# A change to a kernel

A Trainium2 kernel in raw Bass. Each change is traced through the code before it is run; then its result is given, and at the end why.

## The inputs

From the reference program:

~~~python
D_MODEL = 1024
BATCH = 1
SEQ = 256
DEPTH = 1
EPS = 1e-6
CONV_WIDTH = 4
N_BRANCHES = 3
GMLP_WIDTH = D_MODEL
GMLP_GROUPS = 8
GMLP_GROUP_DIM = GMLP_WIDTH // GMLP_GROUPS
GMLP_CHUNK = 128
LRU_WIDTH = D_MODEL
LRU_HEADS = 8
LRU_HEAD_DIM = LRU_WIDTH // LRU_HEADS
LRU_C = 8.0
SSD_WIDTH = D_MODEL
SSD_HEAD_DIM = 64
SSD_HEADS = SSD_WIDTH // SSD_HEAD_DIM
SSD_GROUPS = 4
SSD_HEADS_PER_GROUP = SSD_HEADS // SSD_GROUPS
SSD_STATE = 128
SSD_CHUNK = 128
SSD_CONV_DIM = SSD_WIDTH + 2 * SSD_GROUPS * SSD_STATE
MLP_HIDDEN = 4 * D_MODEL
GMLP_IN = 2 * GMLP_WIDTH
LRU_IN = 2 * LRU_WIDTH
SSD_IN = SSD_WIDTH + SSD_CONV_DIM + SSD_HEADS
GATE_IN = N_BRANCHES * D_MODEL
D_IN = GMLP_IN + LRU_IN + SSD_IN + GATE_IN
SPLIT_POINTS = (GMLP_IN,
                GMLP_IN + LRU_IN,
                GMLP_IN + LRU_IN + SSD_WIDTH,
                GMLP_IN + LRU_IN + SSD_WIDTH + SSD_CONV_DIM,
                GMLP_IN + LRU_IN + SSD_IN)
HEAD_DIM = 64
ATT_HEADS = 8
D_FF = 2816
def setup_inputs(seed=0):
    out = dict(first_inputs(seed))
    for name, value in second_inputs(seed + 1).items():
        if name != "x":
            out[name + "_2"] = value
    return out
def setup_inputs(seed=0):
    import zlib
    import numpy as np
    out = dict(_drawn_inputs(seed))
    spreads = {}
    factors = {'lru_b_r': 8.0,
     'lru_b_i': 6.653,
     'rwkv_w2_2': 2.798,
     'rwkv_k_k_2': 2.768,
     'rwkv_lnx_w_2': 3.679,
     'rwkv_lnx_b_2': 22.2,
     'ffn2_post_g_2': 3.543,
     'attn_out_g_2': 2.824,
     'rwkv_r_k_2': 2.892}
    for name, (base, spread) in spreads.items():
        noise = np.random.default_rng([zlib.crc32(name.encode()), seed]).standard_normal(out[name].shape)
        drawn = base * np.exp(spread * noise) if base else spread * noise
        out[name] = __import__('jax').numpy.asarray(drawn.astype(out[name].dtype))
    for name, factor in factors.items():
        out[name] = (out[name] * factor).astype(out[name].dtype)
    return out
~~~

## The kernel

This version passes the check below. Parts that the changes do not touch are left out, as marked.

~~~python
from contextlib import ExitStack
import numpy as np
import concourse.bass as bass
from concourse import mybir
F32 = mybir.dt.float32
F32R = mybir.dt.float32r
BF16 = mybir.dt.bfloat16
ALU = mybir.AluOpType
ACT = mybir.ActivationFunctionType
AX_X = mybir.AxisListType.X
P = 128
T = 256
D = 1024
KB = D // P
CH = 128
NCH = T // CH
RING = 4
WRING = 6
# ... lines 19 to 21 left out
SSD_HEADS = 16
# ... lines 23 to 25 left out
HD = 64
# ... lines 27 to 32 left out
RWKV_ORDER = (12, 13, 14, 4, 5, 6, 7, 0, 1, 2, 3, 8, 9, 10, 11)
# ... lines 34 to 63 left out
        self.segs, self.mixed, self.tiles, self.rings, self.before = {}, {}, [], [], []
        self.last, self.turn = {}, 0
# ... lines 66 to 69 left out
        self.last[ring] = len(self.rings)
# ... lines 71 to 78 left out
        self.last, self.turn = {}, 1
# ... lines 80 to 145 left out
    return bass.ds(i * size, size)
class Steps:
    def __init__(self, eng, sem):
        self.eng, self.sem, self.n = eng, sem, 0
    def do(self, ins):
        ins.then_inc(self.sem, 1)
        self.n += 1
    def settle(self, back=0):
        self.eng.wait_ge(self.sem, self.n - back)
# ... lines 155 to 161 stand in the diff
    "hid_t hid_hi acc_done tok_ev tok_sq tok_sd diag turned op_hi inv_h inv_wide scale_read mean_h x_scaled "
    "x_final "
    "rope_in att_in masks_in padded us_in lora_in lora_mm lora_sig g_ev kk_norm kd_in "
    "l_ex decay_exp bonus_in bonus_mm rope_mm rope_ev "
    "vt_tr vt_ev s_mm s_ev s_red s_exp p_tr p_ev o_mm o_ev o_sq o_sqrt o_fin o_tr "
    "v_tok_mm v_tok_ev kka cb_made cbaq_made y_att_ev prod_mm nt_ev nt_in qb_ev ac_ev qc_ev ct_ev bt_ev "
    "tt_first u_mm u_ev t_ev tt_mm tt_ev bonus_ev y_taken "
    "x_mm x_ev sa_mm sa_ev yy_mm ss_mm ss_ev y_sq y_sqrt y_norm y_fm y_inner out_done"
).split()
def allocate(nc, ctx):
# ... lines 172 to 183 left out
    k.tri = sb("tri", [P, P])
# ... lines 185 to 197 left out
    k.arena = sb("arena", [P, arena_floats + 6 * KB * T])
    k.operand = {}
    for n, name in enumerate(("A", "B0", "B1")):
        off = arena_at + 4 * (arena_floats + 2 * n * KB * T)
        k.operand[name] = [
            nc.alloc_sbuf_tensor_at(f"operand_{name}_{part}", [P, KB, T], F32R, offset=off + 4 * h * KB * T)
            for h, part in enumerate(("hi", "lo"))]
    k.slots = [ctx.enter_context(nc.psum_tensor(f"product{i}", [P, 512], F32)) for i in range(RING)]
    k.bank = [ctx.enter_context(nc.psum_tensor(f"bank{i}", [P, 512], F32)) for i in range(4)]
    k.conv_bank = [k.bank[0], k.bank[1], k.bank[3]]
    k.decay_bank = k.bank[0:2] + k.slots[0:2]
# ... lines 209 to 218 left out
    k.before = k.plan.before
# ... lines 220 to 237 left out
    def region(start, blocks, width=T):
        return k.arena[:, start:start + blocks * width].rearrange("p (b t) -> p b t", b=blocks)
    pad = T + 3
    k.xbc_pad = region(0, 16, pad)
    k.xdt = region(0, NCH, D)
    k.xdec = k.arena[:, 2048:3072]
    k.state = k.arena[:, 3072:4096]
    k.gm_sq = region(0, 8)
    k.xc = region(4144, 16)
    k.z = region(8240, 8)
    k.v = region(10288, 8)
    k.u = region(12336, 8)
# ... lines 250 to 264 stand in the diff
    k.wi = region(1024, 8, P)
    k.gws = region(20528, 8, P)
    k.bs = region(21552, 8, P)
    k.xb = k.z
    k.r = region(4144, 8)
    k.i = region(4144 + 2048, 8)
    k.a = region(0, 8)
    k.t = region(2048, 8)
    k.sq0 = k.v
    k.sq = k.g
    k.f_tok = k.arena[:, 8240:10288].rearrange("p (m n) -> p m n", m=2)
    k.x_tok = k.arena[:, 12336:14384].rearrange("p (m n) -> p m n", m=2)
# ... lines 277 to 291 left out
    k.reset = k.arena[:, 10784:11808]
# ... lines 293 to 299 left out
    k.cbaq = k.arena[:, tail + 4096:tail + 12288].rearrange("p (w d b t) -> p w d b t", w=4, d=2, b=AB)
    k.att_v = region(tail, NCH, 512)
    k.att_s = region(tail + 1024, 2, 512)
    k.att_p = region(tail + 2048, 2, 512)
    k.att_o = region(tail + 3072, NCH, 512)
    k.att_mask = region(22048, 2)
    units = lambda start: region(start, 8, RC)
    k.vtok = k.arena[:, 4096:5120].rearrange("p (c b v) -> p c b v", b=AB, c=NRC)
    k.masks = k.arena[:, 5120:6144]
# ... lines 309 to 313 left out
    k.xs, k.sa, k.st = units(0), units(512), units(2048)
    k.ysq = k.arena[:, 2560:3072].rearrange("p (c b v) -> p c b v", b=AB, c=2)
    k.ytok = k.pre[:].rearrange("p c (b v) -> p c b v", b=AB)
    k.lora = k.arena[:, tail + 10240:tail + 11776].rearrange("p (w n) -> p w n", w=3)
# ... lines 318 to 321 left out
class Small:
    def __init__(self, k):
# ... lines 324 to 332 left out
        self.ln = s[:, 288:328]
        self.sp = s[:, 328:368]
        self.ea = s[:, 368:384]
        self.adt = s[:, 384:416]
        self.acs = s[:, 416:448]
        self.dz = s[:, 448:464]
        self.ds = s[:, 464:480]
        self.dtb = s[:, 480:496]
        self.alog = s[:, 496:512]
# ... lines 342 to 347 stand in the diff
        self.inv = s[:, 568:570]
        self.inv_sq = s[:, 570:572]
        self.half_gain = s[:, 576:592]
def sync_program(k, sp, a, out):
    sp.dma_start(k.x[:, 0:4, :], a["x"][:, 0:4, :]).then_inc(k.s["x_in"], 16)
    for t, (dram, index, w) in enumerate(k.plan.tiles):
        slot = t % WRING
        if t == 1:
            sp.dma_start(k.x[:, 4:8, :], a["x"][:, 4:8, :]).then_inc(k.s["x_half"], 16)
# ... lines 357 to 359 left out
    for part in range(4):
        b2 = slice(2 * part, 2 * part + 2)
        sp.wait_ge(k.s["out_done"], part + 1)
        sp.dma_start(out[:, b2, :], k.x[:, b2, :]).then_inc(k.s["x_in"], 16)
    sp.wait_ge(k.s["x_in"], 96)
def gpsimd_program(k, pool):
    def low_parts(first, last):
        for t in range(first, last):
            slot, w = t % WRING, k.widths[t]
            pool.wait_ge(k.s["hi_ready"], t + 1)
            for part in (slice(0, w // 2), slice(w // 2, w)):
                last = k.nc.gpsimd.tensor_tensor(k.wlo[:, slot, part], k.raw[:, slot, part],
                                                 k.whi[:, slot, part].bitcast(F32), ALU.subtract)
# ... lines 373 to 383 left out
def block_product(k, ps, slot, op, b, blocks):
    n = slice(b * P, (b + 1) * P)
    mm, w_hi, w_lo = k.nc.tensor.matmul, k.whi[:, slot, n], k.wlo[:, slot, n]
    mm(ps, w_hi, op.hi[:, b, :], start=b == 0, stop=False)
    mm(ps, w_hi, op.lo[:, b, :], start=False, stop=False)
    return mm(ps, w_lo, op.hi[:, b, :], start=False, stop=b == blocks - 1)
# ... lines 390 to 406 left out
        last = block_product(k, k.product[n][:, 0:T], t % WRING, op, b, kt)
    last.then_inc(k.s["tiles_used"], 1)
def dense(k, pe, name, after=None, between=None):
# ... lines 410 to 423 left out
def token_product(k, pe, t, op, j, n, order, ready=None):
    mm, slot, b = k.nc.tensor.matmul, t % WRING, j % KB
# ... lines 426 to 430 left out
    for m, half in order:
        tok = slice(m * P, (m + 1) * P)
        hi, lo = op.hi[:, b, tok], op.lo[:, b, tok]
        ps, cols = k.bank[2 * m + half][:], slice(512 * half, 512 * half + 512)
        mm(ps, hi, k.whi[:, slot, cols], start=j == 0, stop=False)
        mm(ps, lo, k.whi[:, slot, cols], start=False, stop=False)
        last = mm(ps, hi, k.wlo[:, slot, cols], start=False, stop=j == n - 1)
# ... lines 438 to 460 left out
def column_sums(k, src, blocks, bank, weights=None):
    for b in range(blocks):
        last = k.nc.tensor.matmul(bank, (weights or k.ones)[:], src[:, b, :], start=b == 0, stop=b == blocks - 1)
    return last
def tensor_program(k, pe):
    s, mm, c = k.s, k.nc.tensor.matmul, Small(k)
    pe.wait_ge(s["consts_in"], 16 * CONST_DMAS)
    norms = [0]
    def rms_sum(norm, b, src):
        pe.wait_ge(s["sq"], KB * norm + b + 1)
        last = mm(k.bank[0][:, 0:T], k.ones[:], src[:, b, :], start=b == 0, stop=b == KB - 1)
# ... lines 472 to 480 left out
        dense(k, pe, name, after=after)
    def sums_between():
        norm = norms[0]
        norms[0] += 1
        def one(b):
            pe.wait_ge(s["sq"], KB * norm + b + 1)
            last = mm(k.slots[0][:, 0:T], k.ones[:], k.sq[:, b, :], start=b == 0, stop=b == KB - 1)
# ... lines 488 to 500 left out
    for b in range(KB):
        mm(ps, k.wdt_hi[:, b, :], op.hi[:, b, :], start=b == 0, stop=False)
        mm(ps, k.wdt_hi[:, b, :], op.lo[:, b, :], start=False, stop=False)
        last = mm(ps, k.wdt_lo[:, b, :], op.hi[:, b, :], start=False, stop=b == KB - 1)
    last.then_inc(s["dt_mm"], 1)
    def dt_by_token(i):
        if i == 1:
            pe.wait_ge(s["dt_scaled"], 1)
            for ch in range(NCH):
# ... lines 510 to 513 left out
    def x_by_token(n):
        ch, half = n // 2, n % 2
        if n >= 2:
            pe.wait_ge(s["xs_ev"], n - 1)
        for b in range(4):
            last = k.nc.tensor.transpose(k.bank[2 + n % 2][:, b * P:(b + 1) * P],
                                         k.xc[:, half * 4 + b, ch * P:(ch + 1) * P], k.ident[:])
        last.then_inc(s["xs_tr"], 1)
    def cb(ch):
        if ch == 0:
            pe.wait_ge(s["xs_ev"], 4)
        else:
            pe.wait_ge(s["b_ev"], 1)
        for g in range(GROUPS):
            tok = slice(ch * P, (ch + 1) * P)
            last = mm(k.bank[3 - ch][:, g * P:(g + 1) * P], k.xc[:, 8 + g, tok], k.xc[:, 12 + g, tok],
                      start=True, stop=True)
        last.then_inc(s["cb_mm"], 1)
    def states(half):
        for g in range(2):
            gg = half * 2 + g
            last = mm(k.bank[(1, 2)[half]][:, g * 256:(g + 1) * 256], k.bt[:, gg * P:(gg + 1) * P],
                      k.xdec[:, gg * 256:(gg + 1) * 256], start=True, stop=True)
        last.then_inc(s["st_mm"], 1)
    def ssd_inputs(i):
        if i == 1:
            pe.wait_ge(s["dt_made"], 2)
            mm(k.bank[1][:, 0:32], k.tri[:], c.adt, start=True, stop=True)
            mm(k.bank[1][:, 32:64], k.ones[:], c.adt, start=True, stop=True).then_inc(s["dt_mm"], 1)
# ... lines 543 to 549 left out
        elif i == 5:
            pe.wait_ge(s["xs_ev"], 3)
            for g in range(GROUPS):
                last = k.nc.tensor.transpose(k.bank[2][:, g * P:(g + 1) * P], k.xc[:, 8 + g, 0:P], k.ident[:])
            last.then_inc(s["b_tr"], 1)
        elif i == 6:
            cb(0)
            cb(1)
    dense(k, pe, "u", after=ssd_inputs)
    pe.wait_ge(s["xdec"], 1)
    pe.wait_ge(s["dt_made"], 3)
    states(0)
# ... lines 562 to 591 stand in the diff
        column_sums(k, k.gn_sq[:, 2 * g:2 * g + 2, :], 2, k.bank[g // 2][:, (g % 2) * T:(g % 2 + 1) * T]).then_inc(s["gn_mm"], 1)
    pe.wait_ge(s["act_out"], k.act_after["v"])
    pe.wait_ge(s["y_ev"], 8)
    column_sums(k, k.v, KB, k.bank[2][:, 0:T]).then_inc(s["v_stat_mm"], 1)
    dense(k, pe, "gt")
    pe.wait_ge(s["v_sq"], 2)
    column_sums(k, k.gm_sq, KB, k.bank[3][:, 0:T]).then_inc(s["v_stat_mm"], 1)
    dense(k, pe, "gate_c")
    def v_by_token(n):
        ch, half = n // 2, n % 2
# ... lines 602 to 607 left out
    def mix(n):
        if n >= 2:
            pe.wait_ge(s["op_ready"], k.made["y_a"].base + 2 * n - 2)
        for g in (2 * n, 2 * n + 1):
            for ch in range(NCH):
                last = mm(k.bank[n % 2][:, (g % 2) * T + ch * P:(g % 2) * T + (ch + 1) * P],
# ... lines 614 to 633 left out
    def recurrent_gates(b):
# ... lines 635 to 639 left out
        mm(k.bank[2 + b % 2][:, 0:T], k.wr[:, b, :], k.xb[:, b, :], start=True, stop=True)
        mm(k.bank[2 + b % 2][:, T:512], k.wi[:, b, :], k.xb[:, b, :], start=True, stop=True).then_inc(s["ri_mm"], 1)
# ... lines 642 to 649 left out
    def stream_scale():
        for m in range(2):
            pe.wait_ge(s["inv_h"], 1)
            last = mm(k.slots[0][:, T + m * P:T + (m + 1) * P], c.inv[:, m:m + 1].to_broadcast([P, P]), k.ident[:],
                      start=True, stop=True)
        last.then_inc(s["inv_wide"], 1)
    def mixed(name, order, between=None, scale=False):
# ... lines 657 to 661 left out
        for kind, j in m.order[LEAD:]:
# ... lines 663 to 667 left out
            else:
                if scale and slot == m.slot[first] + LEAD + 2:
                    stream_scale()
                if between and slot == m.slot[first] + LEAD + 3:
                    pe.wait_ge(s["scale_read"] if scale else s["rms_sqrt"], 1 if scale else norms[0])
# ... lines 673 to 678 left out
    mixed("ffn1", BY_TOKENS, sums_between(), scale=True)
# ... lines 680 to 682 left out
    def lora(which, src, banks, half=None):
        rows = slice(0, P) if half is None else slice(64 * half, 64 * half + 64)
        for b in range(AB):
            last = mm(banks[b // 2][:, (b % 2) * T:(b % 2 + 1) * T], k.lora[rows, which, b * P:(b + 1) * P],
                      src[rows, :], start=True, stop=True)
        return last
    def by_head(out, lhs, rhs, start=True, stop=True):
        for rows in (slice(0, HD), slice(HD, P)):
            last = mm(out[rows], lhs[rows], rhs[rows], start=start, stop=stop)
# ... lines 692 to 708 left out
    def turn_pairs(pairs):
        for n in pairs:
            for b in (2 * n, 2 * n + 1):
                last = mm(k.bank[n][:, (b % 2) * T:(b % 2 + 1) * T], k.pre[:, 2, 0:P], k.qkv[:, b, :],
                          start=True, stop=True)
            last.then_inc(s["rope_mm"], 1)
    def behind_qkv(i):
        if i == 0:
            pe.wait_ge(s["lora_sig"], 16)
            pe.wait_ge(s["kk_norm"], 1)
            for ch in range(NCH):
                for b in range(AB):
                    last = mm(k.bank[0][:, 8 * ch + 2 * b:8 * ch + 2 * b + 2], k.kk_sq[:, b, ch * P:(ch + 1) * P],
# ... lines 722 to 726 left out
        if i == 3:
            pe.wait_ge(s["kk_norm"], 6)
            for ch in range(NCH):
# ... lines 730 to 742 left out
        if i == 7:
            pe.wait_ge(s["v_tok_ev"], 2)
            pe.wait_ge(s["bonus_in"], 1)
            for b in range(AB):
                last = mm(k.bank[2 + b // 2][:, (b % 2) * T:(b % 2 + 1) * T], k.blk[:], k.bonus[:, b, :],
# ... lines 748 to 758 left out
    for ch in range(NCH):
# ... lines 760 to 763 left out
    def scores(h):
# ... lines 765 to 767 left out
        for it in range(NCH):
            last = mm(k.score_bank[:, it * T:(it + 1) * T], k.qkv[q:q + 64, h // 2, it * P:(it + 1) * P],
                      k.qkv[q:q + 64, 4 + h // 2, :], start=True, stop=True)
        last.then_inc(s["s_mm"], 1)
    def turned_probabilities(h):
# ... lines 773 to 775 left out
        for jt in range(NCH):
            for it in range(NCH):
# ... lines 778 to 780 left out
    def weighted_values(h):
        pe.wait_ge(s["p_ev"], h + 1)
        for it in range(NCH):
            for jt in range(NCH):
                last = mm(k.prob_bank[:, it * 64:it * 64 + 64],
                          k.att_p[:, h % 2, jt * T + it * P:jt * T + (it + 1) * P],
                          k.att_v[:, jt, h * 64:h * 64 + 64], start=jt == 0, stop=jt == NCH - 1)
# ... lines 788 to 798 left out
    def attention_by_feature():
        pe.wait_ge(s["o_fin"], 1)
        for b in range(AB):
            chunks = k.slots[2 + b // 2][:, (b % 2) * T:(b % 2 + 1) * T].rearrange("p (c t) -> p c t", c=NRC)
            for ch in range(NCH):
# ... lines 804 to 818 left out
    def heads(bank, u, lhs, rhs, start=True, stop=True, shared=False):
        for rows in (slice(0, HD), slice(HD, P)):
            last = mm(bank[rows, u * RC:(u + 1) * RC], lhs[rows], rhs[rows], start=start, stop=stop,
# ... lines 822 to 988 left out
    last = seg.n if last is None else last
# ... lines 990 to 1001 left out
def make_operand(k, v, steps, name, first, src, scalar=None):
# ... lines 1003 to 1006 left out
    for b in range(n + 1):
# ... lines 1008 to 1013 left out
        if b > 0:
            steps.settle(1 if b < n else 0)
            hi, lo = op.hi[:, first + b - 1, :].bitcast(F32), op.lo[:, first + b - 1, :]
            if scalar is None:
                ins = k.nc.vector.tensor_tensor(lo, src[b - 1], hi, ALU.subtract)
            else:
                ins = k.nc.vector.scalar_tensor_tensor(lo, src[b - 1], scalar(b - 1), hi, ALU.mult, ALU.subtract)
# ... lines 1021 to 1025 left out
def conv(k, v, steps, piece, bank, src, dst, w, n_blocks, done):
    pair = [(bank[:, j * T:(j + 1) * T], 2 * piece + j) for j in range(2)]
    v.wait_ge(k.s["taps"], done[1] + 1)
    for tap in range(1, 4):
        for part, b in pair:
            if tap > 1:
                steps.settle(1)
            steps.do(k.nc.vector.scalar_tensor_tensor(dst[:, b, :] if tap == 3 else part, src[:, b, tap:tap + T],
                                                      col(k, w, tap * n_blocks + b), part, ALU.mult, ALU.add))
# ... lines 1035 to 1047 left out
def merged_sum(k, v, steps, gate):
    op = k.made["merged"]
    v.wait_ge(k.s["tiles_used"], op.free)
    def write(i, t, j, q, product):
# ... lines 1052 to 1058 left out
        steps.do(k.nc.vector.tensor_tensor(op.lo[:, i, :], product, op.hi[:, i, :].bitcast(F32), ALU.subtract))
# ... lines 1060 to 1063 left out
def vector_program(k, v):
    s, c, nv = k.s, Small(k), k.nc.vector
    st = Steps(v, s["step_v"])
# ... lines 1067 to 1073 left out
    for b in range(KB):
        if b == 0:
            v.wait_ge(s["x_in"], 16)
        if b == 4:
            v.wait_ge(s["hi_ready"], 1)
            nv.tensor_tensor(k.wlo[:, 0, :], k.raw[:, 0, :], k.whi[:, 0, :].bitcast(F32),
                             ALU.subtract).then_inc(s["lo_ready"], 1)
            v.wait_ge(s["x_half"], 16)
        v.wait_ge(s["op_hi"], b + 1)
        nv.scalar_tensor_tensor(op.lo[:, b, :], k.x[:, b, :], col(k, "norm_mix_g", b), op.hi[:, b, :].bitcast(F32),
                                ALU.mult, ALU.subtract).then_inc(s["op_ready"], 1)
# ... lines 1085 to 1094 left out
    def ssd_conv(p):
        conv(k, v, st, p, k.conv_bank[p % 3], k.xbc_pad, k.xc, "ssd_conv_w", 16, ("conv_done", p))
# ... lines 1097 to 1109 left out
    st.do(nv.tensor_tensor(k.wdt_lo[:], k.wdt[:], k.wdt_hi[:].bitcast(F32), ALU.subtract))
# ... lines 1111 to 1116 left out
    for ch in range(NCH):
# ... lines 1118 to 1128 left out
    st.do(nv.tensor_scalar(c.um, c.u, 1.0, None, ALU.subtract))
    st.do(nv.reciprocal(c.ru, c.u))
    st.settle(1)
    st.do(nv.tensor_tensor(c.d, c.e, c.um, ALU.subtract))
# ... lines 1133 to 1141 left out
    for ch in range(NCH):
        st.do(nv.scalar_tensor_tensor(c.adt[:, ch * 16:ch * 16 + 16], c.sp[:, ch * 16:ch * 16 + 16], -1.0,
                                      c.ea, ALU.mult, ALU.mult))
    st.do(nv.tensor_scalar(c.nsp8, c.sp[:, 32:40], -8.0, None, ALU.mult))
    st.do(nv.tensor_scalar(c.psp8, c.sp[:, 32:40], 8.0, None, ALU.mult))
    st.settle()
    v.sem_inc(s["dt_made"], 1)
    vector_to_scalar(k, v, "u", 0, 3)
    v.wait_ge(s["dt_mm"], 3)
# ... lines 1151 to 1156 stand in the diff
        ch, half = n // 2, n % 2
        if n == 0:
            vector_to_scalar(k, v, "u", 3, 5)
        elif n == 2:
            vector_to_scalar(k, v, "u", 5, 6)
        v.wait_ge(s["xs_tr"], n + 1)
        dt = c.sp[:, ch * 16 + half * 8:ch * 16 + half * 8 + 8].unsqueeze(2).to_broadcast([P, 8, 64])
        nv.tensor_tensor(k.xdt[:, ch, half * 512:half * 512 + 512].rearrange("p (h q) -> p h q", h=8),
                         k.bank[2 + n % 2][:].rearrange("p (h q) -> p h q", h=8), dt,
                         ALU.mult).then_inc(s["xs_ev"], 1)
    vector_to_scalar(k, v, "u", 6, 7)
    v.wait_ge(s["xs_ev"], 2)
    v.wait_ge(s["sp_act"], 3)
# ... lines 1170 to 1211 stand in the diff
    def group_norm(half):
        v.wait_ge(s["gn_sqrt"], half + 1)
        st.do(nv.reciprocal(k.gn_rs[:], k.gn_sd[:, half, :]))
        st.settle()
        for b in range(4 * half, 4 * half + 4):
            g = (b // 2) % 2
            st.do(nv.scalar_tensor_tensor(k.z[:, b, :], k.z[:, b, :], col(k, "ssd_norm_g", b),
                                          k.gn_rs[:, g * T:(g + 1) * T], ALU.mult, ALU.mult))
        st.settle()
# ... lines 1221 to 1225 left out
    for half in range(2):
        h4 = slice(4 * half, 4 * half + 4)
        nv.tensor_tensor(k.v[:, h4, :], k.v[:, h4, :], k.rv[:].unsqueeze(1).to_broadcast([P, 4, T]),
                         ALU.subtract).then_inc(s["v_cent"], 1)
# ... lines 1230 to 1238 left out
    nv.tensor_tensor(k.gws, k.gws, k.tri[:].unsqueeze(1).to_broadcast([P, 8, P]), ALU.mult).then_inc(s["gws"], 1)
# ... lines 1240 to 1242 left out
    def halves(name, first, bank):
# ... lines 1244 to 1250 left out
        nv.tensor_tensor(lo, two, hi.bitcast(F32), ALU.subtract).then_inc(s["op_ready"], 2)
    def mixed_values(n):
        v.wait_ge(s["mix_mm"], n + 1)
        two, bank = slice(2 * n, 2 * n + 2), k.bank[n % 2]
        g4 = bank[:].rearrange("p (g c t) -> p g c t", g=2, c=NCH)
        st.do(nv.tensor_tensor(g4, g4, k.bs[:, two, :].unsqueeze(2).to_broadcast([P, 2, NCH, P]), ALU.add))
# ... lines 1257 to 1276 left out
    def lru(half, step):
        blocks = [slice(4 * half + 2 * n, 4 * half + 2 * n + 2) for n in range(2)]
# ... lines 1279 to 1333 left out
    def lows_of(name, src, gain, b):
        op = k.made[name]
        nv.scalar_tensor_tensor(op.lo[:, b, :], src, gain, op.hi[:, b, :].bitcast(F32), ALU.mult,
                                ALU.subtract).then_inc(s["op_ready"], 1)
# ... lines 1338 to 1353 left out
    def low_of_hidden(m, j):
# ... lines 1355 to 1358 left out
        nv.tensor_tensor(op.lo[:, j % KB, :], k.hid[:, j % KB, :], op.hi[:, j % KB, :].bitcast(F32),
                         ALU.subtract).then_inc(s["op_ready"], 1)
# ... lines 1361 to 1424 left out
    def ffn(kind, late=None):
        m, act = k.mixed[kind], k.act_before[kind]
        v.wait_ge(s["tiles_used"], k.made[m.hidden].free)
        for j in range(FF2):
            for part, kind_ in enumerate(("gate", "up")):
                n, ring = m.slot[kind_, j], (2 * j + part) % RING
                v.wait_ge(s["tiles_used"], m.tile[kind_, j] + 1)
                if part == 0 and j >= 2:
                    v.wait_ge(s["act_out"], act + j - 1)
                nv.tensor_tensor(k.pre[:, ring, :], k.product[n][:, 0:T], k.rs[:], ALU.mult).then_inc(s["evacuated"], 1)
                if part == 0 and j:
                    low_of_hidden(m, j - 1)
                if part == 1:
# ... lines 1438 to 1473 left out
    def shifted_sum(i):
        b, part = RWKV_ORDER[i], k.product[first + i][:, T:2 * T]
        v.wait_ge(s["us_in"], i + 1)
        st.do(nv.scalar_tensor_tensor(part, k.upad[:, b, 0:T], col(k, "rwkv_mu_prev_2", b), part, ALU.mult, ALU.add))
        st.settle()
        nv.scalar_tensor_tensor(k.us[:, b, :], k.upad[:, b, 2:2 + T], col(k, "rwkv_mu_next_2", b), part,
# ... lines 1480 to 1489 left out
    def decay_before():
        st.settle()
        nv.tensor_tensor(wide(k.lx), wide(k.lc), wide(k.lw), ALU.subtract).then_inc(s["l_ex"], 1)
# ... lines 1493 to 1504 left out
    def directed_keys(d):
        v.wait_ge(s["kd_in"], d + 1)
        shifted(15)
        d4 = slice(4 * d, 4 * d + 4)
# ... lines 1509 to 1534 left out
    def decayed_keys():
        v.wait_ge(s["decay_exp"], 2)
        for d in range(2):
            for n in range(2):
                two = slice(4 * d + 2 * n, 4 * d + 2 * n + 2)
# ... lines 1540 to 1556 left out
    bc = lambda x, n: x.unsqueeze(1).to_broadcast([P, n, x.shape[-1]])
# ... lines 1558 to 1611 left out
    def attention_scores(h):
# ... lines 1613 to 1616 left out
        nv.scalar_tensor_tensor(sc, k.score_bank[:], -(HD ** -0.5), wide(k.att_mask), ALU.mult,
                                ALU.subtract).then_inc(s["s_ev"], 1)
# ... lines 1619 to 1621 left out
    def attention_out(h):
# ... lines 1623 to 1627 left out
        nv.tensor_tensor(k.att_o[:, :, h * 64:(h + 1) * 64], k.prob_bank[:, 0:P].rearrange("p (i q) -> p i q", i=2),
                         den.unsqueeze(2).to_broadcast([P, 2, 64]), ALU.mult).then_inc(s["o_ev"], 1)
# ... lines 1630 to 1641 left out
    def attention_norm():
# ... lines 1643 to 1646 left out
        nv.tensor_tensor(o, o, sm[:, 160:176].unsqueeze(2).to_broadcast([P, 16, 64]), ALU.mult).then_inc(s["o_fin"], 1)
    def attention_lows():
        op = k.made["y_mix"]
        for b in range(AB):
            v.wait_ge(s["y_att_ev"], 2 * (b // 2) + 2)
            nv.scalar_tensor_tensor(op.lo[:, b, :], k.slots[2 + b // 2][:, (b % 2) * T:(b % 2 + 1) * T],
                                    col(k, "attn_out_g_2", b), op.hi[:, b, :].bitcast(F32), ALU.mult,
                                    ALU.subtract).then_inc(s["op_ready"], 1)
# ... lines 1655 to 1657 left out
    stack8 = k.stack[:].unsqueeze(1).to_broadcast([P, 8, RC])
    def masked(dst, bank, mask):
        return nv.tensor_tensor(by_way(dst), by_way(units(bank)), k.levels[:, :, mask, :].unsqueeze(2).to_broadcast([P, 2, AB, RC]), ALU.mult)
# ... lines 1661 to 1663 left out
    def first_products(j):
# ... lines 1665 to 1670 left out
        nv.tensor_tensor(by_way(k.ttc[j]), by_way(nt), k.levels[:, :, 0, :].unsqueeze(2).to_broadcast([P, 2, AB, RC]),
# ... lines 1672 to 1690 left out
    def new_state(j):
        v.wait_ge(s["ss_mm"], j + 1)
        w = wt[:, :, j].unsqueeze(2).to_broadcast([P, 8, RC])
# ... lines 1694 to 1708 left out
    def y_norm(n, stage):
# ... lines 1710 to 1712 left out
        wide4 = lambda x: x.unsqueeze(3).to_broadcast([P, 2, AB, RC])
# ... lines 1714 to 1718 left out
        elif stage == 1:
            st.do(nv.tensor_tensor(y, y, wide4(mean), ALU.subtract))
# ... lines 1721 to 1739 left out
    def rwkv_outputs(n, b):
        op, two = k.made["y_mix"], slice(b, b + 2)
# ... lines 1742 to 1753 left out
        last = nv.tensor_tensor(lo, y, hi.bitcast(F32), ALU.subtract)
# ... lines 1755 to 1822 left out
    last = seg.n if last is None else last
# ... lines 1824 to 1828 left out
def scalar_function(k, act, name, func, dst, bias=None, first=0):
    base = k.act_before[name]
    def work(i, j, q):
        o = dst[:, at(act, i), :].rearrange("p o t -> p (o t)")
        src = k.pre[:, (base + first + j) % RING, :]
        if bias is None:
            ins = k.nc.scalar.activation(o, src, func)
        else:
            c = COLS[bias[0]] + bias[1]
            ins = k.nc.scalar.activation(o, src, func, bias=k.cols[:, bass.ds(i + c, 1)])
        ins.then_inc(k.s["act_out"], 1)
    return work
def scalar_program(k, act, a):
    s, c, na = k.s, Small(k), k.nc.scalar
    st = Steps(act, s["step_a"])
# ... lines 1844 to 1851 left out
    for half in range(2):
        act.wait_ge(s["x_half" if half else "x_in"], 16)
        for b in range(4 * half, 4 * half + 4):
            f(op.hi[:, b, :], k.x[:, b, :], ACT.Copy, scale=col(k, "norm_mix_g", b)).then_inc(s["op_hi"], 1)
        first_high(half)
    norms = [0]
    def root(bank):
        norms[0] += 1
        act.wait_ge(s["rms_mm"], norms[0])
        f(k.sd[:], bank[:, 0:T], ACT.Sqrt, bias=k.eps[:, 0:1], scale=1.0 / D).then_inc(s["rms_sqrt"], 1)
# ... lines 1862 to 1870 left out
    for dst, name in ((k.gws, "gmlp_w"), (k.bs, "gmlp_b"), (k.blk[:], "blk"), (k.stack[:], "stack"),
                      (k.ident[:], "ident"), (k.tri[:], "tri"), (k.wdt[:], "w_dt"), (c.dtb_alog, "dt_rows")):
        act.dma_start(dst, a[name]).then_inc(s["late_in"], 16)
    root(k.bank[0])
    def first_taps(p):
# ... lines 1876 to 1878 left out
        for j in range(2):
            b = 2 * p + j
            last = f(k.conv_bank[p % 3][:, j * T:(j + 1) * T], k.xbc_pad[:, b, 0:T], ACT.Identity,
                     bias=col(k, "ssd_conv_b", b), scale=col(k, "ssd_conv_w", b))
        last.then_inc(s["taps"], 1)
    def silu(p):
        act.wait_ge(s["conv_done"], p + 1)
        two = slice(2 * p, 2 * p + 2)
        f(k.xc[:, two, :], k.xc[:, two, :], ACT.Silu).then_inc(s["ssd_silu"], 1)
# ... lines 1888 to 1894 left out
    f(c.ea, c.alog, ACT.Exp)
# ... lines 1896 to 1906 left out
    f(c.e, c.ab, ACT.Exp, scale=-1.0).then_inc(s["sp_act"], 1)
    act.wait_ge(s["dt_made"], 1)
    f(c.ln, c.u, ACT.Ln).then_inc(s["sp_act"], 1)
    scalar_segment(k, act, "v", v_gelu(3), 3, 8)
    u_gelu = lambda n: scalar_function(k, act, "u", ACT.Gelu_apprx_tanh, k.u, None, n)
    scalar_segment(k, act, "u", u_gelu(0), 0, 7)
    act.wait_ge(s["dt_made"], 3)
    f(c.ds, c.dz, ACT.Exp).then_inc(s["sp_act"], 1)
    act.wait_ge(s["b_tr"], 1)
    f(k.bt, k.bank[2][:], ACT.Copy).then_inc(s["b_ev"], 1)
    scalar_segment(k, act, "u", u_gelu(7), 7, 8)
# ... lines 1918 to 1929 stand in the diff
    scalar_segment(k, act, "xb")
    for half in range(2):
        act.wait_ge(s["gn_mm"], 2 * half + 2)
        f(k.gn_sd[:, half, :], k.bank[half][:], ACT.Sqrt, bias=k.eps[:, 0:1], scale=1.0 / 256).then_inc(s["gn_sqrt"], 1)
    for half in range(2):
        h4 = slice(4 * half, 4 * half + 4)
        act.wait_ge(s["v_cent"], half + 1)
        f(k.gm_sq[:, h4, :], k.v[:, h4, :], ACT.Square).then_inc(s["v_sq"], 1)
    scalar_segment(k, act, "gt", scalar_function(k, act, "gt", ACT.Gelu_apprx_tanh, k.gt))
    act.wait_ge(s["v_stat_mm"], 2)
    f(k.sd[:], k.bank[3][:, 0:T], ACT.Sqrt, bias=k.eps[:, 0:1], scale=1.0 / D).then_inc(s["v_sqrt"], 1)
    for b in range(KB):
        act.wait_ge(s["v_scaled"], b + 1)
        f(k.v[:, b, :], k.v[:, b, :], ACT.Identity, bias=col(k, "gmlp_ln_b", b)).then_inc(s["v_norm"], 1)
    def lru_taps(n):
# ... lines 1945 to 1947 left out
        for j in range(2):
            b = 2 * n + j
            last = f(k.bank[n % 2][:, j * T:(j + 1) * T], k.xb_pad[:, b, 0:T], ACT.Identity,
                     bias=col(k, "lru_conv_b", b), scale=col(k, "lru_conv_w", b))
# ... lines 1952 to 1963 left out
        ch, half = n // 2, n % 2
# ... lines 1965 to 1972 left out
    for b in range(KB):
# ... lines 1974 to 1977 left out
        f(k.r[:, b, :], k.bank[2 + b % 2][:, 0:T], ACT.Sigmoid, bias=col(k, "lru_b_r", b)).then_inc(s["ri_sig"], 1)
        i = k.bank[2 + b % 2][:, T:512]
        f(i, i, ACT.Sigmoid, bias=col(k, "lru_b_i", b)).then_inc(s["ri_sig"], 1)
    def lru_decay(half):
# ... lines 1982 to 1985 left out
        h4 = slice(4 * half, 4 * half + 4)
        for b in range(4 * half, 4 * half + 4):
            na_a = f(k.a[:, b, :], k.r[:, b, :], ACT.Exp, scale=c.nsp8[:, b:b + 1])
            na_t = f(k.bank[b // 2][:, (b % 2) * T:(b % 2 + 1) * T], k.r[:, b, :], ACT.Tanh,
                     scale=c.psp8[:, b:b + 1])
# ... lines 1991 to 1996 left out
        for bank in k.bank[2 * half:2 * half + 2]:
# ... lines 1998 to 2016 left out
    def token_norm(p, src, order):
        first = {}
        for i, (m, half) in enumerate(order):
# ... lines 2020 to 2022 left out
            if m not in first:
                st.do(f(c.ms[:, m:m + 1], a1, ACT.Identity, bias=k.eps[:, 0:1], scale=1.0 / D))
                first[m] = st.n
            else:
                act.wait_ge(s["step_a"], first[m])
                f(c.sd[:, m:m + 1], a1, ACT.Sqrt, bias=c.ms[:, m:m + 1], scale=1.0 / D).then_inc(s["tok_sd"], 1)
    finals, hid_done = [0], [0]
    def high_of_stream(name, gain):
        op = k.made[name]
        act.wait_ge(s["tiles_used"], op.free)
        for b in range(KB):
            act.wait_ge(s["x_final"], finals[0] + b + 1)
            f(op.hi[:, b, :], k.x[:, b, :], ACT.Copy, scale=col(k, gain, b)).then_inc(s["op_hi"], 1)
# ... lines 2036 to 2044 left out
    for b in range(KB):
        if b % 2 == 0:
            act.wait_ge(s["turned"], 4 * OUT_P + b // 2 + 1)
        f(op.hi[:, b, :], k.slots[b // 2][:, (b % 2) * T:(b % 2 + 1) * T], ACT.Copy,
          scale=col(k, "norm_mlp_g", b)).then_inc(s["op_hi"], 1)
# ... lines 2050 to 2054 left out
    for kind, j in m.order:
# ... lines 2056 to 2058 left out
        if kind == "up":
# ... lines 2060 to 2063 left out
            f(k.pre[:, j % RING, :], k.product[n][:, 0:T], ACT.Relu).then_inc(s["act_out"], 1)
# ... lines 2065 to 2074 left out
    for b in range(KB):
        if b % 2 == 0:
            act.wait_ge(s["turned"], 4 * MLP_P + b // 2 + 1)
        f(k.x[:, b, :], k.slots[b // 2][:, (b % 2) * T:(b % 2 + 1) * T], ACT.Copy,
          scale=col(k, "final_norm_g", b)).then_inc(s["x_final"], 1)
# ... lines 2080 to 2085 left out
    f(k.sd[:], k.sd[:], ACT.Sqrt, bias=k.eps[:, 0:1]).then_inc(s["rms_sqrt"], 1)
# ... lines 2087 to 2116 left out
    def shift_first(i):
        b = RWKV_ORDER[i]
        act.wait_ge(s["padded"], i + 1)
        f(k.product[first + i][:, T:2 * T], k.upad[:, b, 1:T + 1], ACT.Copy, scale=sm[:, b:b + 1]).then_inc(s["us_in"], 1)
    def sigmoids(dst, made, bias):
        act.wait_ge(s["lora_mm"], made)
        for n in range(8):
            f(dst[:, n, :], k.bank[n // 2][:, (n % 2) * T:(n % 2 + 1) * T], ACT.Sigmoid,
              bias=col(k, bias, n)).then_inc(s["lora_sig"], 1)
    rate = float(np.exp(-0.5))
    for i in range(15):
# ... lines 2128 to 2137 left out
        elif i == 9:
            shifted(7)
            for b in range(AB):
                last = f(k.kk_sq[:, b, :], k.us[:, 4 + b, :], ACT.Square, scale=col(k, "rwkv_k_k_2", b))
            last.then_inc(s["kk_norm"], 1)
        elif i == 10:
            for b in range(AB):
                last = f(k.kk[:, b, :], k.us[:, 4 + b, :], ACT.Copy, scale=col(k, "rwkv_k_k_2", b))
        elif i == 11:
            sigmoids(k.ia, 2, "rwkv_a0_2")
        elif i == 13:
            act.wait_ge(s["lora_sig"], 16)
            for d in range(2):
                for b in range(AB):
                    last = f(k.kd[:, 4 * d + b, :], k.ia[:, 4 * d + b, :], ACT.Identity, bias=sm[:, 16 + b:17 + b],
                             scale=col(k, "rwkv_k_a_2", b))
                last.then_inc(s["kd_in"], 1)
    for i in range(12):
        scalar_segment(k, act, "qkv", None, i, i + 1)
        if i == 0:
            act.wait_ge(s["l_ex"], 1)
            f(k.en, k.lc, ACT.Exp, scale=rate).then_inc(s["decay_exp"], 1)
        elif i == 1:
            f(k.lx, k.lx, ACT.Exp, scale=-rate).then_inc(s["decay_exp"], 1)
            act.wait_ge(s["kk_norm"], 3)
            f(sm[:, 224:240], sm[:, 208:224], ACT.Sqrt).then_inc(s["kk_norm"], 1)
        elif i == 2:
            act.wait_ge(s["kk_norm"], 5)
            f(k.kk_wide.rearrange("p n (h q) -> p (n h) q", q=HD),
              sm[:, 240:256].unsqueeze(2).to_broadcast([P, 16, HD]), ACT.Copy).then_inc(s["kk_norm"], 1)
# ... lines 2168 to 2174 left out
        elif i == 4:
            act.wait_ge(s["decay_exp"], 1)
            f(k.lc, k.lc, ACT.Exp, scale=-rate).then_inc(s["decay_exp"], 1)
# ... lines 2178 to 2182 left out
    for ch in range(NCH):
        act.wait_ge(s["vt_tr"], ch + 1)
        f(k.att_v[:, ch, :], k.slots[ch][:], ACT.Copy).then_inc(s["vt_ev"], 1)
    def attention_exp(h):
        act.wait_ge(s["s_red"], h + 1)
        for it in range(NCH):
            x = k.att_s[:, h % 2, it * T:(it + 1) * T]
            last = f(x, x, ACT.Exp, bias=sm[:, 80 + 2 * h + it:81 + 2 * h + it], scale=-1.0,
# ... lines 2191 to 2204 left out
    def attention_root():
        act.wait_ge(s["o_sq"], 1)
        f(sm[:, 144:160], sm[:, 128:144], ACT.Sqrt, bias=k.eps[:, 0:1], scale=1.0 / HD).then_inc(s["o_sqrt"], 1)
    def attention_highs():
        op = k.made["y_mix"]
        act.wait_ge(s["o_tr"], 1)
        for b in range(AB):
            f(op.hi[:, b, :], k.slots[2 + b // 2][:, (b % 2) * T:(b % 2 + 1) * T], ACT.Copy,
              scale=col(k, "attn_out_g_2", b)).then_inc(s["y_att_ev"], 1)
    def y_root(n):
        c0 = 256 + 32 * n
        act.wait_ge(s["y_sq"], n + 1)
        f(sm[:, c0 + 16:c0 + 24], sm[:, c0 + 8:c0 + 16], ACT.Sqrt, bias=k.eps[:, 1:2],
          scale=1.0 / HD).then_inc(s["y_sqrt"], 1)
# ... lines 2219 to 2277 left out
def second_constants():
# ... lines 2279 to 2291 left out
        before = (s < r) if d == 0 else (s > r)
# ... lines 2293 to 2295 left out
    return {
        "rope_cos": np.cos(ang), "rope_sin": np.sin(ang), "rope_turn": turn,
        "att_mask": logs.reshape(NCH, P, T).transpose(1, 0, 2),
# ... lines 2299 to 2331 left out
def layouts(i):
    w = i["w_in"][0]
    o_z, o_xbc, o_dt = 4096, 5120, 7168
    h = {
# ... lines 2336 to 2339 left out
        "x_tok": i["x"][0].reshape(NCH, P, D).transpose(1, 0, 2),
# ... lines 2341 to 2365 left out
    h["tri"] = (r[:, None] <= r[None, :]).astype(np.float32)
# ... lines 2367 to 2382 left out
~~~

## The check

Each version is built for the chip and then run in the instruction-level simulator with its race detector on. The run must end, and the outputs must be finite and agree with the reference within bounds. A version can fail by a data race, a semaphore race, a deadlock, NaN or inf, wrong values, a read of memory that it has not written, or a refusal by the build. The simulator fills memory that was never written with NaN and refuses most reads of bytes that still belong to an earlier tile.

## Change 1, to the kernel above

~~~diff
--- before.py
+++ after.py
@@ -155,7 +155,7 @@
 SMALL_EVENTS = (
     "x_in x_half consts_in late_in lru_w_in step_v step_a sq rms_mm rms_sqrt hi_ready lo_ready tiles_used evacuated "
     "act_out op_ready zeroed taps ssd_silu conv_done dt_mm dt_scaled sp_z sp_act dt_made "
-    "xs_tr xs_ev b_tr b_ev cb_mm cbm xdec st_mm st_ev rb_mm e_min e_exp ex_exp mt ce y_mm y_ev "
+    "xs_tr xs_ev b_tr b_ev cb_mm cbm xdec st_mm st_ev rb_mm e_exp mt ce y_mm y_ev "
     "yz gn_sq gn_mm gn_sqrt gn_done "
     "v_stat_mm v_cent v_sq v_sqrt v_scaled v_norm v_tr v_ev gws mix_mm "
     "lru_conv ri_mm ri_sig gated_in lru_at lru_q lru_sqrt "
@@ -250,15 +250,16 @@
     k.xb_pad = region(2048, 8, pad)
     k.gt = region(14384, 8)
     k.g = region(16432, 8)
-    k.mt = region(16432, 2)
-    k.ex = region(16432 + 512, 2, P)
-    k.ce = region(16432 + 768, 2, P)
+    by_pair = lambda start, width: k.arena[:, start:start + 4 * width].rearrange("p (n h t) -> p n h t", n=2, h=2)
+    k.mt = by_pair(16432, T)
+    k.ex = by_pair(16432 + 1024, P)
+    k.ce = by_pair(16432 + 1536, P)
+    k.e = by_pair(14384, T)
     k.gn_sq = k.gt
     k.vt = region(4144, NCH, D)
     k.m = region(18480, 8)
     k.cbm = region(18480, NCH * GROUPS, P)
     k.bt = k.arena[:, 18480 + 1024:18480 + 1536]
-    k.e = region(18480 + 1536, 2)
     k.gn_rs = k.arena[:, 18480:18480 + 512]
     k.gn_sd = region(18480 + 1024, 2, 512)
     k.wr = region(0, 8, P)
@@ -342,6 +343,7 @@
         self.dtb_alog = s[:, 480:512]
         self.nsp8 = s[:, 512:520]
         self.psp8 = s[:, 520:528]
+        self.nacs = s[:, 528:560]
         self.ss = s[:, 560:564]
         self.ms = s[:, 564:566]
         self.sd = s[:, 566:568]
@@ -562,30 +564,34 @@
     pe.wait_ge(s["cbm"], 2)
     states(1)
     pe.wait_ge(s["st_ev"], 2)
-    def rb(h):
-        if h >= 4:
-            pe.wait_ge(s["e_min"], h - 3)
-            pe.wait_ge(s["ex_exp"], h - 3)
-        for ch in range(NCH):
-            last = mm(k.decay_bank[h % 4][:, ch * P:(ch + 1) * P],
-                      c.adt[:, ch * 16 + h:ch * 16 + h + 1].to_broadcast([P, P]), k.tri[:],
-                      start=True, stop=True)
+    def rb(n):
+        if n >= 4:
+            pe.wait_ge(s["e_exp"], n - 3)
+        for i in range(2):
+            h = 2 * n + i
+            for ch in range(NCH):
+                last = mm(k.decay_bank[n % 4][:, i * T + ch * P:i * T + (ch + 1) * P],
+                          c.adt[:, ch * 16 + h:ch * 16 + h + 1].to_broadcast([P, P]), k.tri[:],
+                          start=True, stop=True)
         last.then_inc(s["rb_mm"], 1)
     pe.wait_ge(s["evacuated"], k.segs["u"].start + 8)
     rb(0)
     rb(1)
-    for h in range(SSD_HEADS):
-        if h + 2 < SSD_HEADS:
-            rb(h + 2)
-        b, q = h // 2, 64 * (h % 2)
-        y = k.bank[2 + b % 2]
-        if h % 2 == 0 and b >= 2:
-            pe.wait_ge(s["y_ev"], b - 1)
-        pe.wait_ge(s["ce"], h + 1)
-        mm(y[q:q + 64, 0:P], k.xdt[:, 0, h * 64:h * 64 + 64], k.mt[:, h % 2, 0:P], start=True, stop=True)
-        mm(y[q:q + 64, P:T], k.xdt[:, 1, h * 64:h * 64 + 64], k.mt[:, h % 2, P:T], start=True, stop=False)
-        mm(y[q:q + 64, P:T], k.state[:, h * 64:h * 64 + 64], k.ce[:, h % 2, :], start=False,
-           stop=True).then_inc(s["y_mm"], 1)
+    for n in range(SSD_HEADS // 2):
+        if n + 2 < SSD_HEADS // 2:
+            rb(n + 2)
+        y = k.bank[2 + n % 2]
+        if n >= 2:
+            pe.wait_ge(s["y_ev"], n - 1)
+        pe.wait_ge(s["mt"], n + 1)
+        for i in range(2):
+            h, q = 2 * n + i, 64 * i
+            mm(y[q:q + 64, 0:P], k.xdt[:, 0, h * 64:h * 64 + 64], k.mt[:, n % 2, i, 0:P], start=True, stop=True)
+            mm(y[q:q + 64, P:T], k.xdt[:, 1, h * 64:h * 64 + 64], k.mt[:, n % 2, i, P:T], start=True, stop=False)
+            if i == 0:
+                pe.wait_ge(s["ce"], n + 1)
+            last = mm(y[q:q + 64, P:T], k.state[:, h * 64:h * 64 + 64], k.ce[:, n % 2, i, :], start=False, stop=True)
+        last.then_inc(s["y_mm"], 1)
     dense(k, pe, "xb")
     for g in range(GROUPS):
         pe.wait_ge(s["gn_sq"], g + 1)
@@ -1151,6 +1157,7 @@
     st.do(nv.tensor_copy(c.acs, k.bank[1][:, 0:32]))
     st.settle()
     st.do(nv.tensor_tensor(c.dz, k.bank[1][:, 32:48], c.acs[:, 0:16], ALU.subtract))
+    st.do(nv.tensor_scalar(c.nacs, c.acs, -1.0, None, ALU.mult))
     st.settle()
     v.sem_inc(s["dt_made"], 1)
     for n in range(4):
@@ -1170,42 +1177,30 @@
     nv.tensor_tensor(k.xdec.rearrange("p (h q) -> p h q", h=16), k.xdt[:, 0, :].rearrange("p (h q) -> p h q", h=16),
                      c.ds.unsqueeze(2).to_broadcast([P, 16, 64]), ALU.mult).then_inc(s["xdec"], 1)
     vector_to_scalar(k, v, "u", 7, 8)
+    cbm = k.cbm.rearrange("p (g c) t -> p g c t", c=NCH)
     for ch in range(NCH):
         v.wait_ge(s["cb_mm"], ch + 1)
-        nv.tensor_tensor(k.cbm[:, ch * 4:ch * 4 + 4, :], k.bank[3 - ch][:].rearrange("p (g t) -> p g t", g=4),
+        nv.tensor_tensor(cbm[:, :, ch, :], k.bank[3 - ch][:].rearrange("p (g t) -> p g t", g=4),
                          k.tri[:].unsqueeze(1).to_broadcast([P, 4, P]), ALU.mult).then_inc(s["cbm"], 1)
     v.wait_ge(s["cbm"], 2)
-    cbm = k.cbm.rearrange("p (c g) t -> p c g t", c=NCH)
-    def least(h):
-        v.wait_ge(s["rb_mm"], h + 1)
-        if h >= 2:
-            v.wait_ge(s["e_exp"], h - 1)
-        for ch in range(NCH):
-            last = nv.tensor_scalar(k.e[:, h % 2, ch * P:(ch + 1) * P], k.decay_bank[h % 4][:, ch * P:(ch + 1) * P],
-                                    c.acs[:, ch * 16 + h:ch * 16 + h + 1], 0.0, ALU.subtract, ALU.min)
-        last.then_inc(s["e_min"], 1)
     def y_out(b):
-        v.wait_ge(s["y_mm"], 2 * b + 2)
+        v.wait_ge(s["y_mm"], b + 1)
         nv.scalar_tensor_tensor(k.xc[:, b, :], k.xc[:, b, :], col(k, "ssd_d", b), k.bank[2 + b % 2][:, 0:T],
                                 ALU.mult, ALU.add).then_inc(s["y_ev"], 1)
         v.wait_ge(s["y_ev"], b + 1)
         nv.tensor_tensor(k.z[:, b, :], k.z[:, b, :], k.xc[:, b, :], ALU.mult).then_inc(s["yz"], 1)
-    least(0)
-    for h in range(SSD_HEADS):
-        if h + 1 < SSD_HEADS:
-            least(h + 1)
-        g = h // 4
-        v.wait_ge(s["e_exp"], h + 1)
-        if h >= 2:
-            v.wait_ge(s["y_mm"], h - 1)
-        nv.tensor_tensor(k.mt[:, h % 2, :].rearrange("p (c t) -> p c t", c=NCH),
-                         k.e[:, h % 2, :].rearrange("p (c t) -> p c t", c=NCH), cbm[:, :, g, :],
-                         ALU.mult).then_inc(s["mt"], 1)
-        v.wait_ge(s["ex_exp"], h + 1)
-        v.wait_ge(s["mt"], h + 1)
-        nv.tensor_tensor(k.ce[:, h % 2, :], k.xc[:, 12 + g, P:T], k.ex[:, h % 2, :], ALU.mult).then_inc(s["ce"], 1)
-        if h % 2 == 1 and h >= 3:
-            y_out(h // 2 - 1)
+    for n in range(SSD_HEADS // 2):
+        g = n // 2
+        v.wait_ge(s["e_exp"], n + 1)
+        if n >= 2:
+            v.wait_ge(s["y_mm"], n - 1)
+        nv.scalar_tensor_tensor(k.mt[:, n % 2], k.e[:, n % 2], 1.0,
+                                cbm[:, g].rearrange("p c t -> p (c t)").unsqueeze(1).to_broadcast([P, 2, T]), ALU.min,
+                                ALU.mult).then_inc(s["mt"], 1)
+        nv.tensor_tensor(k.ce[:, n % 2], k.xc[:, 12 + g, P:T].unsqueeze(1).to_broadcast([P, 2, P]), k.ex[:, n % 2],
+                         ALU.mult).then_inc(s["ce"], 1)
+        if n:
+            y_out(n - 1)
     y_out(7)
     nv.memset(k.xb_pad[:, :, 0:3], 0.0)
     vector_evacuate(k, v, "xb", padded(k.xb_pad))
@@ -1918,12 +1913,17 @@
     for half in range(2):
         act.wait_ge(s["st_mm"], half + 1)
         f(k.state[:, half * 512:half * 512 + 512], k.bank[(1, 2)[half]][:], ACT.Copy).then_inc(s["st_ev"], 1)
-    for h in range(SSD_HEADS):
-        act.wait_ge(s["e_min"], h + 1)
-        if h >= 2:
-            act.wait_ge(s["ce"], h - 1)
-        f(k.ex[:, h % 2, :], k.decay_bank[h % 4][:, P:T], ACT.Exp).then_inc(s["ex_exp"], 1)
-        f(k.e[:, h % 2, :], k.e[:, h % 2, :], ACT.Exp).then_inc(s["e_exp"], 1)
+    for n in range(SSD_HEADS // 2):
+        act.wait_ge(s["rb_mm"], n + 1)
+        if n >= 2:
+            act.wait_ge(s["ce"], n - 1)
+        bank = k.decay_bank[n % 4]
+        for i in range(2):
+            for ch in range(NCH):
+                h, part = ch * 16 + 2 * n + i, slice(ch * P, (ch + 1) * P)
+                f(k.e[:, n % 2, i, part], bank[:, i * T + ch * P:i * T + (ch + 1) * P], ACT.Exp, bias=c.nacs[:, h:h + 1])
+        f(k.ex[:, n % 2], bank[:].rearrange("p (h c t) -> p h c t", h=2, c=NCH)[:, :, 1, :],
+          ACT.Exp).then_inc(s["e_exp"], 1)
     for g in range(GROUPS):
         act.wait_ge(s["yz"], 2 * g + 2)
         f(k.gn_sq[:, 2 * g:2 * g + 2, :], k.z[:, 2 * g:2 * g + 2, :], ACT.Square).then_inc(s["gn_sq"], 1)
~~~

### Trace

Step 1, the hunks in order.
- SMALL_EVENTS: `e_min` and `ex_exp` go.
- Arena: `mt`, `ex`, `ce` become [P, 2, 2, w] at 16432, 17456, 17968. `e` moves from 20016 to 14384.
- Small: adds `nacs` at 528:560.
- PE: `rb(n)` fills a whole bank of `decay_bank` for two heads; the y loop runs 8 pairs and uses `e_exp`, `y_ev`, `mt`, `ce`, `y_mm`.
- DVE: makes `nacs`; `cbm` is stored as (g c); `least` goes; `mt` and `ce` are made per pair.
- ACT: four `Exp` with bias `nacs`, one `Exp` into `ex`, one `e_exp` per pair.

Step 2, removed semaphores. The waits on `e_min` were in `rb` and in the ACT loop, those on `ex_exp` in `rb` and the DVE loop. All four sites are rewritten in the diff, so no printed wait on either name remains.

Step 3, arena bounds. `by_pair` takes 4*width floats. `mt` is 16432..17456, `ex` 17456..17968, `ce` 17968..18480, and `cbm` starts at 18480. `cbm` is 8 blocks of 128, ending at 19504, where `bt` begins. `e` is 14384..15408, above `u`, which ends at 14384. None of these live buffers overlap. The new `e` does lie under `k.gt` and `k.gn_sq = k.gt`, taken up in step 9.

Step 4, `nacs`. Columns 528:560 lie between `psp8` (ends at 528) and `ss` (starts at 560); other names in the left-out lines of Small cannot be checked. `acs` is settled before `dz`, and the copy with -1.0 is followed by `st.settle()` and the increment of `dt_made` to 3. ACT waits for `dt_made` 3 before `c.ds`. The bias is written in time.

Step 5, arithmetic. The index is `ch * 16 + 2 * n + i`, the head's column in chunk ch, and `exp(rb - acs)` followed by min with 1.0 equals exp of min with 0. On the unused triangle the argument is positive and may overflow to inf; the min turns that into 1 before the product with a zero of `cbm`. Does an intermediate inf count? The ranges of `A_log` and `dt` are in left-out lines, so this stays a possibility only. `ex` takes chunk 1 of each head through `[:, :, 1, :]`, shape [P, 2, 128] on both sides.

Step 6, `cbm`. Written as `cbm[:, :, ch, :]`, shape [P, 4, 128], and read as `cbm[:, g]` with c and t adjacent, 256 contiguous floats, broadcast over two heads. Group g = n // 2 covers heads 4g..4g+3. For n = 5 the heads are 10 and 11, group 2, correct. `xc[:, 12 + g, P:T]` matches. All operands of the DVE instructions that make `mt` and `ce` are in SBUF, starting at partition 0.

Step 7, PSUM. `rb(0)` to `rb(3)` take bank0, bank1, slots0, slots1. Before them PE waits for `st_ev` 2 (bank1 read out) and for `evacuated` of all eight u blocks. `rb(4)` waits for `e_exp` 1, which is incremented by the last of pair 0's five ACT instructions. The Trainium skill's PSUM page calls ScalarE's queue strict FIFO, and the increment stands on the last instruction. Four start=True products in one bank each write their own columns and none accumulates later, so cleared bits are harmless. The y groups use rows 0:64 and 64:128, separate quadrants; within each, the P:T start and its accumulate are adjacent. PE at n = 2 waits for `y_ev` 1, the read of bank 2 by `y_out(0)`. At n = 7 it waits for `y_ev` 6, the read of bank 3 by `y_out(5)`. `dense("xb")` follows `ce` 8, itself behind `e_exp` 8, so the slots are free.

Step 8, two-slot reuse inside the loop. DVE at n = 2 waits for `y_mm` 1 before rewriting `mt` and `ce` slot 0; `y_mm` is on pair 0's last product, and matmuls complete in program order. ACT at n = 2 waits for `ce` 1 before rewriting `e` and `ex` slot 0. The read of `ex` is that very instruction; the read of `e` is `mt(0)`, just ahead on the FIFO DVE queue. The old `v.wait_ge(s["mt"], h + 1)` before `ce` is gone, so this rests on in-order completion alone. `ce` does not read `mt`, so no data dependence needs the wait.

Step 9, what ACT does after the loop. Its next printed lines are `act.wait_ge(s["yz"], 2 * g + 2)` and the `Square` into `k.gn_sq[:, 2 * g:2 * g + 2, :]`. `gn_sq` is at 14384, so g = 0 writes 14384..14896, exactly `e` slot 0, and g = 1 writes 14896..15408, exactly slot 1. Are the last reads of `e` over? Slot 0 is last read by `mt(6)`, slot 1 by `mt(7)`.

ACT's last loop trip, n = 7, waits for `rb_mm` 8 and `ce` 6. `ce` 6 is pair 5. For g = 0 it then waits for `yz` 2, which `y_out(1)` raises in DVE trip n = 2, long past. `rb_mm` 8 comes from `rb(7)`, issued in PE trip 5 before that trip's `mt` wait, and implies nothing about `mt(6)`. So the highest DVE instruction known complete to ACT is `ce(5)`. After it DVE still has `y_out(4)` and then `mt(6)`, which reads `k.e[:, 0]`. ACT may run its five Exps for pair 7 and then the Square over the same bytes, with no semaphore between that write and the read.

Step 10, g = 1. It waits for `yz` 4, from `y_out(3)` in DVE trip 4. `mt(7)` reads slot 1 in trip 7. That is unordered too, and by a wider margin. In the base kernel `e` sat at 20016, clear of `gn_sq`, so the early Square was harmless there. For g = 2 the Square writes 15408 and up, outside `e`.

Step 11, weighing. The pair of accesses in steps 9 and 10, ACT writing `gn_sq` blocks 0 to 3 and DVE reading `e` in `mt(6)` and `mt(7)`, lacks an ordering on every schedule. The overflow of step 5 depends on unseen values and is absorbed by the min. Wrong values could follow from the race but rank behind it. The forecast is a data race in SBUF at 14384..15408.

Verdict before the run: it fails with a data race (chance of passing: 5 in 100).

### Result

The version produced NaN or inf.

~~~text
NonfiniteError: dt.float32@product0_set+256:[[512, 128], [1, 128]]_acted has 364 nonfinite elements, 2.2216796875%
~~~

## Trying a fix

Step 5 had the overflow: product0_set+256 is slots[0], decay_bank[2], i=1, ch=0, head 5 or 13, 364 of 16384 results; the check precedes the later min. A repair must clamp before Exp, here with Relu on ACT. Steps 9 and 10 had the hidden race, which a wait on mt closes.

~~~diff
--- before.py
+++ after.py
@@ -156,5 +156,5 @@
     "x_in x_half consts_in late_in lru_w_in step_v step_a sq rms_mm rms_sqrt hi_ready lo_ready tiles_used evacuated "
     "act_out op_ready zeroed taps ssd_silu conv_done dt_mm dt_scaled sp_z sp_act dt_made "
-    "xs_tr xs_ev b_tr b_ev cb_mm cbm xdec st_mm st_ev rb_mm e_exp mt ce y_mm y_ev "
+    "xs_tr xs_ev b_tr b_ev cb_mm cbm xdec st_mm st_ev rb_mm e_min e_exp mt ce y_mm y_ev "
     "yz gn_sq gn_mm gn_sqrt gn_done "
     "v_stat_mm v_cent v_sq v_sqrt v_scaled v_norm v_tr v_ev gws mix_mm "
@@ -344,5 +344,4 @@
         self.nsp8 = s[:, 512:520]
         self.psp8 = s[:, 520:528]
-        self.nacs = s[:, 528:560]
         self.ss = s[:, 560:564]
         self.ms = s[:, 564:566]
@@ -1158,5 +1157,4 @@
     st.settle()
     st.do(nv.tensor_tensor(c.dz, k.bank[1][:, 32:48], c.acs[:, 0:16], ALU.subtract))
-    st.do(nv.tensor_scalar(c.nacs, c.acs, -1.0, None, ALU.mult))
     st.settle()
     v.sem_inc(s["dt_made"], 1)
@@ -1922,7 +1920,11 @@
             for ch in range(NCH):
                 h, part = ch * 16 + 2 * n + i, slice(ch * P, (ch + 1) * P)
-                f(k.e[:, n % 2, i, part], bank[:, i * T + ch * P:i * T + (ch + 1) * P], ACT.Exp, bias=c.nacs[:, h:h + 1])
-        f(k.ex[:, n % 2], bank[:].rearrange("p (h c t) -> p h c t", h=2, c=NCH)[:, :, 1, :],
-          ACT.Exp).then_inc(s["e_exp"], 1)
+                last = f(k.e[:, n % 2, i, part], bank[:, i * T + ch * P:i * T + (ch + 1) * P], ACT.Relu,
+                         bias=c.acs[:, h:h + 1], scale=-1.0)
+        last.then_inc(s["e_min"], 1)
+        f(k.ex[:, n % 2], bank[:].rearrange("p (h c t) -> p h c t", h=2, c=NCH)[:, :, 1, :], ACT.Exp)
+        act.wait_ge(s["e_min"], n + 1)
+        f(k.e[:, n % 2], k.e[:, n % 2], ACT.Exp, scale=-1.0).then_inc(s["e_exp"], 1)
+    act.wait_ge(s["mt"], SSD_HEADS // 2)
     for g in range(GROUPS):
         act.wait_ge(s["yz"], 2 * g + 2)
~~~

Relu gives max(acs - rb, 0), so Exp with scale -1.0 has no positive argument and equals the old clamped form. The wait on e_min orders the in-place read, and e_exp still follows every read of the bank. Waiting for mt 8 orders Square after both last reads of e, and mt 8 needs nothing behind that wait. One semaphore returns, still one fewer than the base. The remaining risk is a left-out user of the wider buffers at 14384 to 18480. Chance of passing: 85 in 100.

The patched version passed the check.

The run confirms that the clamped arguments and the added wait pass together; neither hunk was tested alone, and the patched version was not run on a chip. The patch cures both faults. "A repair must clamp before Exp" is too strong: masking the argument would also do. It gives up the single biased `Exp` and `nacs`. The `Square` for g = 0 needs only `mt` 7, so the wait for `mt` 8 is stricter than that one needs. `ALU.min` with 1.0 is now redundant.

## Why change 1 failed

The check's own rule decides: a version fails by NaN or inf, and the message applies this to an activation's result, not only to the outputs. Before the change, `ALU.subtract, ALU.min` bounded the argument. On a chip min would presumably give 1 and the zero of `cbm` then 0 (not run). For the race: a semaphore value orders nothing that comes after its increment on that engine.

The trace in hindsight. Step 5 reached the place and asked whether an intermediate inf counts, but left that open as "a possibility only". Its "the min turns that into 1 before the product with a zero of `cbm`" likely holds for the final value, but it does nothing for the write of `k.e`. Step 11 then closed the question wrongly with "absorbed by the min". The input ranges are not printed, yet the removed `least` clamped before `Exp`, and a chunk sums 128 decays, so a mean above about 0.7 per token overflows.

The ranking in step 11 was also wrong by its own order of events. The `Exp` of pair 2 or 6 runs before any `Square` into `gn_sq`, so an overflow there is met first.

The race of steps 9 and 10 stands on the printed waits, though no run reported it. The patched version keeps `k.e` at 14384 and closes it with `act.wait_ge(s["mt"], SSD_HEADS // 2)` before the `Square` loop.

To carry over. When a clamp moves from before an exponential to after it, bound the exponential's own output over the masked elements too, since this check refuses inf in an intermediate even if a later min and a zero mask remove it.
